# A change to a kernel

A Trainium2 kernel in raw Bass. Each change is traced through the code before it is run; then its result is given, and at the end why.

## The inputs

From the reference program:

~~~python
D_MODEL = 1024
BATCH = 1
SEQ = 256
DEPTH = 2
CTX_LEN = 256
GRID_W = 64
N_HEADS = 8
HEAD_DIM = 64
V_DIM = 2 * HEAD_DIM
QK_W = N_HEADS * 2 * HEAD_DIM
ATTN_WIDTH = N_HEADS * V_DIM
N_FGROUPS = 4
FGROUP_DIM = 128
FOURIER_WIDTH = N_FGROUPS * FGROUP_DIM
F_OFF = 2 * QK_W + ATTN_WIDTH
G_OFF = F_OFF + FOURIER_WIDTH
IN_WIDTH = G_OFF + 2 * D_MODEL
D_FF = 2816
AXIS_DIM = HEAD_DIM // 2
ROPE_BASE = 10000.0
Q_BLOCK = 128
N_MOD = 9
EPS = 1e-6
DEPTH_2 = 1
HEAD_DIM_A = 64
WIDTH_A = D_MODEL // 2
N_HEADS_A = WIDTH_A // HEAD_DIM_A
HEAD_DIM_B = 64
WIDTH_B = D_MODEL // 2
N_HEADS_B = WIDTH_B // HEAD_DIM_B
CONV_K = 5
CHUNK = 64
N_DIR = 2
N_GROUPS = 4
EXPERTS_PER_GROUP = 8
N_EXPERTS = N_GROUPS * EXPERTS_PER_GROUP
TOP_K = 2
D_EXPERT = D_MODEL // 4
N_MOD_2 = 6
NEG_INF = -1e30
SPLIT_WIDTHS = (3 * WIDTH_A, WIDTH_A, 2 * N_DIR * N_HEADS_A,
                2 * WIDTH_B, WIDTH_B, WIDTH_B, 2 * N_DIR * N_HEADS_B, 2 * D_MODEL)
D_IN = sum(SPLIT_WIDTHS)
def setup_inputs(seed=0):
    out = dict(first_inputs(seed))
    for name, value in second_inputs(seed + 1).items():
        if name != "x":
            out[name + "_2"] = value
    return out
def setup_inputs(seed=0):
    import zlib
    import numpy as np
    out = dict(_drawn_inputs(seed))
    spreads = {}
    factors = {'b_mod': 3.855,
     'b_gate': 8.0,
     'lam_params': 3.078,
     'subln_g': 2.938,
     'ada_b_2': 4.746,
     'norm_mix_g_2': 8.0,
     'norm_ffn_g_2': 8.0,
     'gdn_norm_g_2': 8.0,
     'mlstm_i_bias_2': 64.0,
     'mlstm_f_bias_2': 3.054,
     'mlstm_norm_g_2': 64.0,
     'final_norm_g_2': 8.107}
    for name, (base, spread) in spreads.items():
        noise = np.random.default_rng([zlib.crc32(name.encode()), seed]).standard_normal(out[name].shape)
        drawn = base * np.exp(spread * noise) if base else spread * noise
        out[name] = __import__('jax').numpy.asarray(drawn.astype(out[name].dtype))
    for name, factor in factors.items():
        out[name] = (out[name] * factor).astype(out[name].dtype)
    return out
~~~

## The kernel

This version passes the check below. Parts that the changes do not touch are left out, as marked.

~~~python
import itertools
import math
from contextlib import ExitStack
import numpy as np
import concourse.bass as bass
from concourse import mybir
ALU = mybir.AluOpType
ACT = mybir.ActivationFunctionType
AX = mybir.AxisListType
F32 = mybir.dt.float32
F32R = mybir.dt.float32r
D = 1024
# ... lines 13 to 43 left out
    for half, pos in ((0, t // 64), (1, t % 64)):
# ... lines 45 to 89 left out
LAT = [(0, 256)]
# ... lines 91 to 103 left out
class Tally:
    def __init__(self, sem, book):
        self.sem, self.book, self.n = sem, book, 0
    def inc(self, *event, by=1):
        self.n += by
        if event:
            self.mark(*event)
        return self.sem, by
    def mark(self, *event):
        assert event not in self.book, event
        self.book[event] = (self.sem.name, self.n)
    def now(self):
        return self.sem, self.n
# ... lines 117 to 119 left out
        for load in loads:
# ... lines 121 to 133 left out
    for half in range(2):
# ... lines 135 to 153 left out
        for load in loads:
# ... lines 155 to 172 left out
UNIT = 2048
UNITS = 19
QUADS = [("first", 0), ("first", 1), ("first", 2), ("beyond", 0), ("first", 3), ("beyond", 1), ("first", 4), ("beyond", 2),
         ("first", 5), ("beyond", 3), ("first", 6), ("first", 7)]
FOURS = len(QUADS)
def slots_of(p):
    kind, n = QUADS[p]
    return range(4 * n, 4 * n + 4) if kind == "first" else range(MAIN + 4 * n, MAIN + 4 * n + 4)
# ... lines 181 to 209 left out
        for half in range(2):
# ... lines 211 to 264 left out
def program(nc, ws, cols_d, c0_d, c1_d, c2_d, c3_d, eup_d, edn_d, out_d, known):
    with ExitStack() as ctx:
        book = {}
        def sb(name, shape):
            return ctx.enter_context(nc.sbuf_tensor(name, shape, F32))
        sems = {}
        def tally(name):
            s = ctx.enter_context(nc.semaphore(name))
            sems[name] = s
            return Tally(s, book)
        def at(*event):
            name, value = known[event] if known else ("columns_in", 1)
            return sems[name], value
        columns_in = tally("columns_in")
        ident_in = tally("ident_in")
        x_in = tally("x_in")
        rope_in = tally("rope_in")
        consts2_in = tally("consts2_in")
# ... lines 283 to 288 stand in the diff
        hi_done = tally("act_high_parts")
        low_done = tally("dve_low_parts")
        act = tally("act_results")
        dve = tally("dve_results")
        modsum = tally("dve_adaln_steps")
        extra_full = [tally(f"extra{i}_full") for i in range(UNITS)]
        masks = tally("pool_masks")
        mirrored = tally("pool_mirrored")
        X = sb("X", [128, 8, 512])
        wr = [sb(f"wr{i}", [128, SLOTW]) for i in range(SLOTS)]
        arena = (nc.sbuf_base + 31) // 32 * 32
        U = sb("U", [128, 8, 512])
# ... lines 301 to 303 left out
        CC = sb("CC", [128, NC0])
        K = sb("K", [128, NCOL])
        M = sb("M", [128, 2, 2, 72])
# ... lines 307 to 311 left out
        RS = sb("RS", [128, 512])
        st = sb("st", [128, 64])
        eps = sb("eps", [128, 1])
# ... lines 315 to 319 left out
        ps_tiles = [ctx.enter_context(nc.psum_tensor(f"ps{i}", [128, 512], F32)) for i in range(7)]
        NB = ctx.enter_context(nc.psum_tensor("nb", [128, 512], F32))
# ... lines 322 to 340 left out
        ident, ones, bones = CC[:, 0:128], CC[:, 128:256], CC[:, 256:384]
# ... lines 342 to 366 left out
        def split_tiles(sets, u):
            src = raw_tile(u)
# ... lines 369 to 394 left out
        def high_parts(e, sp, new=None):
            for n in sp.to_make() if new is None else new:
                event, load, q, first, last = sp.units[n]
                if first:
                    e.wait_ge(*at("loaded", load))
                free = sp.free_before(n)
                if free is not None:
                    e.wait_ge(*at(*free))
                e.copy(sp.tiles(n)[0], raw_tile(sp.units[n])).then_inc(*hi_done.inc("high", event))
        def low_parts(e, sp, new=None):
            for n in sp.to_make() if new is None else new:
# ... lines 406 to 408 left out
                e.tensor_tensor(lv, raw_tile(sp.units[n]), hv.bitcast(F32), ALU.subtract).then_inc(*low_done.inc("low", event))
# ... lines 410 to 424 left out
        def pe_cond_row(e, at_f, c, x):
# ... lines 426 to 431 left out
            i.then_inc(*sums.inc("cond spread", at_f, c, x))
        def act_cond_row(e, at_f, c, x):
            e.wait_ge(*at("cond spread", at_f, c, x))
# ... lines 435 to 440 left out
        def dve_mods(e, mods, n, l, f):
            for load, c, q, first, last in mods.take(n):
                ch = load[-1]
                w = weights(load).rearrange("p (q d) -> p q d", q=4)
                if first:
                    e.wait_ge(*at("loaded", load))
                    e.wait_ge(*at("cond row", spread_at(l, f, c), c, 1))
                e.wait_ge(*modsum.now())
                to = M2[:, 4 * ch + q:4 * ch + q + 1] if load[0] == "ada" else M[:, load[1], c, 4 * ch + q:4 * ch + q + 1]
                e.scalar_tensor_tensor(out=ACC[:, :], in0=w[:, q, :], scalar=1.0, in1=cb_rows[c], op0=ALU.mult, op1=ALU.mult,
                                       accum_out=to).then_inc(*modsum.inc())
# ... lines 452 to 463 left out
        def pe_mod_rows(e, ch):
# ... lines 465 to 469 left out
            e.wait_ge(*at("loaded", load))
# ... lines 471 to 476 left out
        def pe_mod_cols(e, ch):
# ... lines 478 to 482 left out
            i.then_inc(*sums.inc("mod turned", ch))
# ... lines 484 to 486 left out
        def dve_mod_cols(e, ch):
            b = psum.of("mod cols", ch)
            e.wait_ge(*at("mod turned", ch))
# ... lines 490 to 492 left out
        def pe_begin(e):
# ... lines 494 to 502 left out
            i.then_inc(*sums.inc("stats", "load"))
# ... lines 504 to 508 left out
        def act_begin(e):
# ... lines 510 to 517 left out
            for k in range(8):
                e.activation(first_squares[k], X[:, k, :], ACT.Square).then_inc(*act.inc("square", "load", k))
            e.wait_ge(*at("eps"))
# ... lines 521 to 548 left out
        def dve_first_norm(e, name, segs, gain, scale, sp):
# ... lines 550 to 556 left out
            def low(k):
# ... lines 558 to 590 left out
        def act_square(e, prev, k, T, gain=None):
# ... lines 592 to 602 left out
            e.activation(q[:, 0:T], X[:, k, 0:T], ACT.Square).then_inc(*act.inc("square", prev, k))
        def act_root_table(e):
            e.activation(st[:, 56:57], eps[:, :], ACT.Sqrt).then_inc(*act.inc())
        def dve_square_sum(e, prev, k, T):
# ... lines 607 to 611 left out
            e.tensor_tensor(RS[:, 0:T], RS[:, 0:T], rot.of("square sum", prev, k)[:, 0:T], ALU.add).then_inc(
                *dve.inc("square sum", prev, k))
        def pe_stats(e, prev, T, nb_free):
# ... lines 615 to 624 left out
            i.then_inc(*sums.inc("stats", prev))
        def pe_means(e, prev, T, nb_free):
# ... lines 627 to 630 left out
            e.matmul(NB[:, 0:T], ones, rot.of("stats", prev)[:, 0:T], start=False, stop=True, skip_group_check=True).then_inc(
                *sums.inc("stats", prev))
            sums.mark("stats", prev, 0)
        def act_inverse_root(e, name, prev, T):
            e.wait_ge(*at("stats", prev))
            e.activation(NB[:, 0:T], NB[:, 0:T], ACT.Ln, scale=1.0 / D, bias=eps[:, :]).then_inc(*act.inc())
            e.wait_ge(*act.now())
            e.activation(NB[:, 0:T], NB[:, 0:T], ACT.Exp, scale=-0.5).then_inc(*act.inc("spread", name))
        def dve_gains(e, segs, gain, scale, ks=slice(0, 8)):
# ... lines 640 to 644 left out
        def act_square_half(e, prev, k, c):
# ... lines 646 to 655 left out
            e.activation(q[:, lo:hi], X[:, k, lo:hi], ACT.Square).then_inc(*act.inc("square", prev, k, c))
        def dve_square_sum_half(e, prev, held, k, c):
# ... lines 658 to 660 left out
            e.tensor_tensor(RS[:, lo:hi], RS[:, lo:hi], rot.of("square sum", prev, k)[:, lo:hi], ALU.add).then_inc(
# ... lines 662 to 664 left out
        def pe_means_first(e, prev, nb_free):
# ... lines 666 to 669 left out
            e.matmul(NB[:, 0:256], ones, rot.of("stats", prev)[:, 0:256], start=False, stop=True, skip_group_check=True).then_inc(
                *sums.inc("stats", prev, 0))
        def pe_means_second(e, prev, held, name):
# ... lines 673 to 680 left out
            e.matmul(b[:, 0:256], ones, rot.of("stats", prev)[:, 256:512], start=False, stop=True,
                     skip_group_check=True).then_inc(*sums.inc("stats", prev, 1))
# ... lines 683 to 686 left out
        def act_roots(e, name, prev, c):
            b = norm_bank(name, c)
            e.wait_ge(*at("stats", prev, c))
            e.activation(b, b, ACT.Ln, scale=1.0 / D, bias=eps[:, :]).then_inc(*act.inc())
            e.wait_ge(*act.now())
            e.activation(b, b, ACT.Exp, scale=-0.5).then_inc(*act.inc("spread", name, c))
        def unsplit(k, lo, hi):
            return BIG[:, 4096 + 512 * k + lo:4096 + 512 * k + hi]
        def act_u_high(e, name, c, shift, k):
            lo, hi = BOTH[c]
            e.wait_ge(*at("scaled", name, c, k))
            e.activation(UH[:, k, lo:hi], unsplit(k, lo, hi), ACT.Identity, bias=shift[:, c, k:k + 1]).then_inc(
                *act.inc("u high", name, c, k))
        def dve_scaled(e, name, c, k):
            lo, hi = BOTH[c]
            if k == 0:
                e.wait_ge(*at("spread", name, c))
# ... lines 704 to 800 left out
        def pe_first_halves(e, name, first, means, between):
            def part(g, c, k):
                unit, wh, wl, b, old = first[g]
                lo, hi = BOTH[c]
                if (c, k) == (0, 0):
                    if old:
                        e.wait_ge(*at(*old))
                    e.wait_ge(*at("low", unit))
# ... lines 809 to 829 left out
        def act_norm_u(e, name, prev, shift):
            act_inverse_root(e, name, prev, 256)
            for k in range(8):
                e.wait_ge(*at("scaled", name, k))
                e.activation(U[:, k, 0:256], U[:, k, 0:256], ACT.Identity, bias=shift[:, 0, k:k + 1],
                             scale=AB[:, 0, k:k + 1]).then_inc(*act.inc("u", name, k))
        def dve_norm_u(e, name, gain, scale):
            dve_gains(e, LAT, gain, scale)
            e.wait_ge(*at("spread", name))
            for k in range(8):
                e.tensor_tensor(U[:, k, 0:256], X[:, k, 0:256], NB[:, 0:256], ALU.mult).then_inc(*dve.inc("scaled", name, k))
# ... lines 841 to 847 stand in the diff
                    dve.mark("u", name, k)
        def pe_pair_means(e, name, prev):
            e.wait_ge(*at("scaled", prev[:3], 7))
            e.wait_ge(*at("square sum", prev, 6))
            small = eps[:, 0:1].to_broadcast([128, 128])
            e.matmul(NB[:, 256:512], ones, RS[:, 256:512], start=True, stop=False, skip_group_check=True)
            e.matmul(NB[:, 256:512], small, RS[:, 0:256], start=False, stop=False, skip_group_check=True)
            e.wait_ge(*at("square", prev, 7))
            last = rot.of("stats", prev)
            e.matmul(NB[:, 256:512], ones, last[:, 256:512], start=False, stop=False, skip_group_check=True)
            e.matmul(NB[:, 256:512], small, last[:, 0:256], start=False, stop=True, skip_group_check=True).then_inc(
                *sums.inc("pair sums", name))
            e.wait_ge(*at("spread", name))
            e.matmul(NB[:, 0:256], ones, RS[:, 0:256], start=True, stop=False, skip_group_check=True)
            e.matmul(NB[:, 0:256], ones, last[:, 0:256], start=False, stop=True, skip_group_check=True).then_inc(
                *sums.inc("stats", prev))
        def act_norm_pair(e, name, prev, shift):
            e.wait_ge(*at("pair sums", name))
            e.wait_ge(*at("eps squared"))
            e.activation(NB[:, 256:512], NB[:, 256:512], ACT.Ln, scale=1.0 / D, bias=st[:, 57:58]).then_inc(*act.inc())
            e.wait_ge(*act.now())
            e.activation(RS[:, 256:512], NB[:, 256:512], ACT.Exp, scale=-0.5).then_inc(*act.inc("spread", name))
# ... lines 870 to 873 left out
            e.wait_ge(*at("stats", prev))
            e.activation(NB[:, 0:256], NB[:, 0:256], ACT.Ln, scale=1.0 / D, bias=eps[:, :]).then_inc(*act.inc())
            e.wait_ge(*act.now())
            e.activation(NB[:, 0:256], NB[:, 0:256], ACT.Exp, scale=-0.5).then_inc(*act.inc("first spread", name))
        def dve_norm_pair(e, name, first_gain, gain, scale):
# ... lines 879 to 881 left out
            e.wait_ge(*at("spread", name))
            for k in range(8):
                e.tensor_tensor(U[:, k, 0:256], X[:, k, 0:256], RS[:, 256:512], ALU.mult).then_inc(*dve.inc("scaled", name, k))
        def dve_first_block_out(e, first_gain, i):
            if i == 0:
                e.wait_ge(*at("first spread", "nmix"))
            for k in (2 * i, 2 * i + 1):
                e.scalar_tensor_tensor(out=X[:, k, 0:256], in0=X[:, k, 0:256], scalar=first_gain[:, k:k + 1],
                                       in1=NB[:, 0:256], op0=ALU.mult, op1=ALU.mult).then_inc(*dve.inc())
            yield
        def dve_add_x(e, name, j, b, gate, segs):
            for c, (lo, hi) in enumerate(segs):
                i = e.scalar_tensor_tensor(out=X[:, j, lo:hi], in0=b[:, lo:hi], scalar=gate[:, c, j:j + 1],
                                           in1=X[:, j, lo:hi], op0=ALU.mult, op1=ALU.add)
                i.then_inc(*dve.inc())
            dve.mark("x", name, j)
# ... lines 898 to 912 left out
        def pe_ffn(e, l, f, prev, segs, nb_free):
# ... lines 914 to 925 left out
            def first_products(g, k):
                unit, wh, wl, b, old = first[g]
                if k == 0:
                    if old:
                        e.wait_ge(*at(*old))
                    e.wait_ge(*at("low", unit))
# ... lines 932 to 960 left out
            for half in range(2):
                for p in range(0 if half else 2, 11):
                    for x in range(2):
# ... lines 964 to 967 left out
                        e.wait_ge(*at("low", unit))
# ... lines 969 to 973 left out
                for j in range(8 - len(held)):
# ... lines 975 to 977 left out
                    for part, (k0, k1) in enumerate(((0, 8), (8, 11))):
                        unit, wh, wl = sp.use()
                        e.wait_ge(*at("low", unit))
# ... lines 981 to 987 left out
                for c in range(2 if held else 0):
                    lo, hi = BOTH[c]
                    for j, uses in zip(held, parts):
# ... lines 991 to 993 left out
                        for (unit, wh, wl), (k0, k1) in zip(uses, ((0, 8), (8, 11))):
                            if not c:
                                e.wait_ge(*at("low", unit))
# ... lines 997 to 1045 left out
        def dve_ffn(e, l, f, prev, segs, add=None):
# ... lines 1047 to 1054 left out
            gain, scale = col(f"g{l}", 8 * i, 8), ml[:, :, (3 * i + 1) * 8:(3 * i + 2) * 8]
# ... lines 1056 to 1062 left out
            def low(half, p):
# ... lines 1064 to 1126 left out
        def in_splits(l):
            free = [("out", l, 0, 1, j, part, "used") for j in (6, 7) for part in range(2)]
            return Splits(mix_units(l, "in"), [FS[3]] + [FS[i] for i in MIX_SETS[l]], AHEAD["in"], free, 1)
        def gate_splits(l):
# ... lines 1131 to 1133 left out
            free = [("score", l, n, 1, 1) for n in done]
# ... lines 1135 to 1317 left out
        def act_mixer(e, l, prev):
# ... lines 1319 to 1329 left out
            for n, qk in enumerate((1, 0)):
                for h in range(8):
# ... lines 1332 to 1337 left out
                    by = 1.0 if qk else -0.125
# ... lines 1339 to 1604 left out
        INV = big(4096, 32, 128)
        uv_at = off[0]
        uv = big(2048, 2, 2, 512)
        SP = big(2048, 4, 512)
# ... lines 1609 to 1620 left out
        turned = [blocks, system]
# ... lines 1622 to 1626 left out
        CTE = CA[:, 1608:1992].rearrange("p (t x) -> p t x", t=2)
        CTB = CA[:, 1352:1608].rearrange("p (t a x) -> p t a x", t=2, a=2)
# ... lines 1629 to 1646 left out
        m2 = M2[:, :].rearrange("p (a c k) -> p a c k", c=1, k=8)
# ... lines 1648 to 1784 left out
        def act_row_high(e, tag, parts, src, p=slice(0, 64)):
            e.copy(parts[p, :], src[p, :]).then_inc(*act.inc("row high", tag))
        def dve_row_low(e, tag, parts, src, p=slice(0, 64)):
# ... lines 1788 to 1881 left out
        def act_gdn_logs(e, c):
            e.wait_ge(*at("head sums", c))
            e.activation((LNK, LNQ)[c][0:64, :], psum.of("head log", c)[0:64, 0:256], ACT.Ln, scale=(1.0, 64.0)[c],
                         bias=(eps, eps64)[c][0:64, :]).then_inc(*act.inc("head log", c))
# ... lines 1886 to 1952 left out
        def dve_blocks(e, h):
# ... lines 1954 to 1956 left out
            to = blocks.rearrange("p (y a) -> p a y", a=32)[:, 4 * h:4 * h + 4, :].rearrange("p (d t) y -> p d t y", d=2)
# ... lines 1958 to 1983 left out
        def inverse_places(dr, g):
            p = slice(32 * g, 32 * g + 32)
            to = INV[p, :, p].rearrange("p (h d t) i -> p h d t i", d=2, t=2)[:, :, dr]
            src = turned[dr][p, :].rearrange("p (i h d t) -> p h d t i", h=8, d=2, t=2)[:, :, dr]
# ... lines 1988 to 2039 left out
        def dve_rhs(e, h):
# ... lines 2041 to 2043 left out
            for x, (src, o) in enumerate(((vtok, 64), (ktok, 0))):
                to = halves_of(r)[:, :, x, :].rearrange("p (d t) e -> p d t e", d=2)
                by = CTE[:, :, o + h:o + h + 33:32].rearrange("p t d -> p d t").unsqueeze(3).to_broadcast([128, 2, 2, 64])
# ... lines 2047 to 2102 left out
        def act_solve(e):
            for n in range(11):
                if n in (1, 2, 4, 6, 8):
                    act_conv(e, "mlstm", 3 + n // 2)
                if n >= 4 and n % 2 == 0:
                    f = (n - 4) // 2
                    e.wait_ge(*at("solved", f))
                    to = uv[:, :, :, 128 * f:128 * f + 128].rearrange("p d t (r e) -> p (d t) r e", r=2)
# ... lines 2111 to 2553 left out
        def act_log_exp(e):
            e.preload_act_table_set("natural_log_exp_and_others")
# ... lines 2556 to 2674 left out
        def act_mlstm(e):
# ... lines 2676 to 2678 left out
            for h in range(8):
# ... lines 2680 to 2684 left out
                for dr in range(2):
                    for tt in range(2):
                        o = dr * 256 + tt * 128
                        e.activation(r[:, o:o + 128], b[:, o:o + 128], ACT.Exp,
                                     bias=CTB[:, tt, 0, 32 * dr + h:32 * dr + h + 1]).then_inc(*act.inc())
# ... lines 2690 to 2707 left out
            for f in range(4):
# ... lines 2709 to 2714 left out
                e.activation(r[:, 0:256], hbT[:, f, :], ACT.Square).then_inc(*act.inc("b square", f))
# ... lines 2716 to 2718 left out
                e.activation(r[:, 256:512], psum.of("b root", f)[:, 256:512], ACT.Ln, scale=1.0 / 64, bias=eps[:, :]).then_inc(
                    *act.inc())
                e.wait_ge(*act.now())
                e.activation(r[:, 256:512], r[:, 256:512], ACT.Exp, scale=-0.5).then_inc(*act.inc("b root", f))
# ... lines 2723 to 2785 left out
        def pe_merge(e):
            for j in range(8):
                pe_branch(e, 1, j)
            for c in range(2):
                load = ("wout2", c)
                w = weights(load).rearrange("p (k n) -> p k n", k=8)
                e.wait_ge(*at("loaded", load))
# ... lines 2793 to 2832 left out
        def small(*shape):
# ... lines 2834 to 2847 left out
        count, extra, upto, before = (small(32) for _ in range(4))
# ... lines 2849 to 2857 left out
        acc_bank = [ps_tiles[i] for i in range(4)]
# ... lines 2859 to 2864 left out
        places = [(wr[last[3]][:, UNIT:2 * UNIT], ("slot free", loads[-5]))]
# ... lines 2866 to 2877 left out
        place_of, free_with = {}, {}
        free = [(m, place[1]) for m, place in enumerate(places)]
        for load in eloads:
            m = next(i for i, (x, event) in enumerate(free) if load[1] < MAIN or x != in_x)
            place_of[load], free_with[load] = free.pop(m)
            if place_of[load] not in once:
                free.append((place_of[load], ("slot free", load)))
        issue_order = sorted(range(len(eloads)), key=lambda i: (late.get(i, i), i in late))
        def up_weights(n, h, k):
            t = places[place_of["eup", n, h]][0]
            if place_of["eup", n, h] == in_x:
                return t[:, 2 * k:2 * k + 2, :]
            return t.rearrange("p (k f) -> p k f", k=4)[:, k, :]
# ... lines 2891 to 2898 stand in the diff
                kind, n, h = load
                if n >= MAIN:
                    continue
# ... lines 2902 to 2910 stand in the diff
                kind, n, h = load
                if n < MAIN:
                    continue
                e.wait_ge(*at(*free_with[load]))
                src = eup_d.rearrange("r (h w) -> (r h) w", h=2) if kind == "eup" else edn_d
                o = (16 * h if kind == "eup" else 32) + n - MAIN
                e.indirect_dma_start(places[place_of[load]][0], None, src,
                                     bass.IndirectOffsetOnAxis(ap=extra_ids[:, o:o + 1], axis=0),
                                     bounds_check=8191 if kind == "eup" else 4095, oob_is_err=False).then_inc(
                                         *extra_full[place_of[load]].inc("loaded", load, by=16))
# ... lines 2921 to 2955 left out
        def dve_router(e):
# ... lines 2957 to 2960 left out
            e.wait_ge(*at("router turned"))
# ... lines 2962 to 2975 left out
            for x in range(4):
                e.wait_ge(*at("by token", x))
                e.tensor_tensor(UTL[:, x, :], psum.of("by token low", x)[:, :], UTH[:, x, :].bitcast(F32), ALU.subtract).then_inc(
# ... lines 2979 to 3015 left out
            e.tensor_reduce(ca, place, AX.X, ALU.max).then_inc(*dve.inc())
            step(e, e.tensor_reduce(cb, place, AX.X, ALU.add))
            step(e, e.tensor_tensor(cb, cb, ca, ALU.subtract))
            for tt in range(2):
                step(e, e.tensor_scalar(RS[:, :], iota, ca[:, tt, :], None, ALU.is_equal))
                for n in range(4):
                    c = 128 * QUADS.index(("beyond", n))
                    e.scalar_tensor_tensor(out=PM[:, tt, c:c + 128], in0=iota[:, 128 * n:128 * n + 128], scalar=cb[:, tt, :],
                                           in1=RS[:, 128 * n:128 * n + 128], op0=ALU.is_equal, op1=ALU.add).then_inc(*dve.inc())
# ... lines 3025 to 3027 left out
        def act_router(e):
            for x in range(4):
                e.wait_ge(*at("u turned", x))
                e.copy(UTH[:, x, :], psum.of("by token low", x)[:, :]).then_inc(*act.inc("by token", x))
            e.wait_ge(*at("group exponents"))
            e.activation(ex4, t4, ACT.Exp).then_inc(*act.inc())
            e.wait_ge(*at("runner up"))
            e.activation(ex, ex, ACT.Exp).then_inc(*act.inc("runner up exp"))
        def pe_router(e):
# ... lines 3037 to 3041 left out
            e.wait_ge(*at("loaded", load))
# ... lines 3043 to 3047 left out
            def by_token(x):
# ... lines 3049 to 3054 left out
                i.then_inc(*moved.inc("u turned", x))
# ... lines 3056 to 3062 left out
            i.then_inc(*moved.inc("router turned"))
# ... lines 3064 to 3076 left out
        def pe_collect(e, g, n):
# ... lines 3078 to 3080 left out
            if n == 0:
                e.wait_ge(*at("slot rows", g))
            if g == 0 and n == 0:
                e.wait_ge(*at("by token", 3))
                e.wait_ge(*at("by token low", 3))
# ... lines 3086 to 3099 left out
        def pe_slot_weights(e, g):
# ... lines 3101 to 3109 left out
            i.then_inc(*sums.inc("slot weight sums", g))
        def dve_slot_weights(e, g):
            b = work_psum.of("slot weights", g)[:, 0:64].rearrange("p (a e) -> p a e", e=32)
            e.wait_ge(*at("slot weight sums", g))
            for a in range(2):
                kind, n = QUADS[2 * g + a]
                e.tensor_tensor(t64[:, a, :], b[:, a, :], own[:, n, :] if kind == "first" else theirs[:, n, :], ALU.mult).then_inc(
# ... lines 3117 to 3120 left out
        def pe_up(e, p, h):
# ... lines 3122 to 3126 left out
            for n in slots_of(p):
                e.wait_ge(*at("loaded", ("eup", n, h)))
            for k in range(4 * h, 4 * h + 4):
                if p % 2 == 0 and k % 2 == 0:
                    e.wait_ge(*at("collected", p // 2, k // 2))
                for x, n in enumerate(slots_of(p)):
# ... lines 3133 to 3136 left out
            for n in slots_of(p):
                sums.mark("slot free", ("eup", n, h))
        def pe_turn(e, p):
            b = up_psum.of("turned out", p)
            e.wait_ge(*at("act", p))
            for q in range(2):
                transp(e, b[:, 128 * q:128 * q + 128], act_rot.of("act turned", p)[:, 128 * q:128 * q + 128])
# ... lines 3144 to 3154 stand in the diff
                for q in range(2):
                    for x, n in enumerate(slots_of(p)):
                        o = 32 * x
# ... lines 3158 to 3168 stand in the diff
                for part in (OL, OH):
                    i = e.matmul(acc_bank[j // 2][:, o:o + 256], part[:, 128 * j:128 * j + 128], PT[p % 2][:, :],
                                 start=p == 0 and j % 2 == 0 and part is OL, stop=p == FOURS - 1 and part is OH,
# ... lines 3172 to 3180 stand in the diff
                pe_collect(e, 0, n)
            pe_slot_weights(e, 0)
            for g in range(FOURS // 2):
                a, b = 2 * g, 2 * g + 1
                pe_up(e, a, 0)
                pe_up(e, b, 0)
                pe_up(e, a, 1)
                if g:
                    pe_return(e, a - 1)
                pe_up(e, b, 1)
                pe_turn(e, a)
                if g < FOURS // 2 - 1:
                    pe_collect(e, g + 1, 0)
                    pe_collect(e, g + 1, 1)
                pe_down(e, a)
                pe_turn(e, b)
                if g < FOURS // 2 - 1:
                    pe_collect(e, g + 1, 2)
# ... lines 3199 to 3206 stand in the diff
                e.wait_ge(*at(*old))
            e.wait_ge(*at("up", p))
            e.activation(s[:, 0:256], up_psum.of("turned out", p)[:, 0:256], ACT.Silu).then_inc(*act.inc("silu", p))
        def act_turned(e, n):
            b = up_psum.of("turned out", n)
            e.wait_ge(*at("act turned", n))
            if n >= 2:
                e.wait_ge(*at("down", n - 2, 1))
            e.copy(actT[n % 2][:, :, :], b[:, 0:256].rearrange("p (q n) -> p q n", q=2)).then_inc(*act.inc("act T", n))
# ... lines 3216 to 3223 stand in the diff
                e.copy(OH[:, 512 * h:512 * h + 512], work_psum.of("out low", n, h)[:, :]).then_inc(*act.inc("out high", n, h))
        def act_experts(e):
            for n in range(4):
                collected(e, act, 0, n, e.copy)
            for g in range(FOURS // 2):
                a, b = 2 * g, 2 * g + 1
                act_silu(e, a)
                act_silu(e, b)
                act_turned(e, a)
                if g < FOURS // 2 - 1:
                    collected(e, act, g + 1, 0, e.copy)
                act_out(e, a)
# ... lines 3236 to 3260 stand in the diff
                                ALU.subtract).then_inc(*dve.inc("out low", n, h))
        def dve_experts(e):
            for g in range(FOURS // 2):
                a, b = 2 * g, 2 * g + 1
                dve_act(e, a)
                dve_act(e, b)
                if g < FOURS // 2 - 1:
                    collected(e, dve, g + 1, 1, e.tensor_copy)
                dve_out(e, a)
# ... lines 3270 to 3280 stand in the diff
            e.dma_start(K[:, :], cols_d).then_inc(*columns_in.inc("columns", by=16))
            e.dma_start(CC[:, :], c0_d).then_inc(*ident_in.inc("ident", by=16))
            o = 128 * 4096
            for n, load in enumerate(loads):
                if n == 0:
                    e.dma_start(X[:, :, :].rearrange("p a b -> p (a b)"), ws[0:128 * 4096].rearrange("(p w) -> p w", p=128)).then_inc(
                        *x_in.inc("x", by=16))
                if load == ("gates2",):
                    e.wait_ge(*at("x", ("ffn", 1, 1, 1), 7))
                    e.dma_start(CA[:, 0:NC2], c2_d).then_inc(*consts2_in.inc("consts2", by=16))
                if load == ("router",):
                    e.wait_ge(*at("mlstm out", 3))
                    e.dma_start(CA[:, 0:NC3], c3_d).then_inc(*consts3_in.inc("consts3", by=16))
                if n >= SLOTS:
                    e.wait_ge(*at("slot free", loads[n - SLOTS]))
# ... lines 3296 to 3299 left out
            for k, n in ((3, 4), (5, 2), (7, 2)):
                e.wait_ge(*at("u", "fin2", k))
                s = slice(k + 1 - n, k + 1)
                e.dma_start(out_d.rearrange("p (k t) -> p k t", k=8)[:, s, :], U[:, s, 0:256]).then_inc(*out_stored.inc(by=16))
            e.wait_ge(*out_stored.now())
        @block.tensor
        def _(e):
            pe_begin(e)
            pe_ffn(e, 0, 0, "load", BOTH, None)
            pe_mixer(e, 0, ("ffn", 0, 0, 1), ("ffn", 0, 0))
            pe_ffn(e, 0, 1, ("mix", 0), BOTH, ("mix", 0))
            pe_ffn(e, 1, 0, ("ffn", 0, 1, 1), BOTH, ("ffn", 0, 1))
            pe_mixer(e, 1, ("ffn", 1, 0, 1), ("ffn", 1, 0))
            pe_ffn(e, 1, 1, ("mix", 1), LAT, ("mix", 1))
            pe_second(e, ("ffn", 1, 1, 1))
# ... lines 3315 to 3321 stand in the diff
            act_ffn(e, 0, 0, "load", BOTH)
            act_mixer(e, 0, ("ffn", 0, 0, 1))
            act_ffn(e, 0, 1, ("mix", 0), BOTH)
            act_ffn(e, 1, 0, ("ffn", 0, 1, 1), BOTH)
            act_mixer(e, 1, ("ffn", 1, 0, 1))
            act_ffn(e, 1, 1, ("mix", 1), LAT, col("fin"))
            act_second(e, ("ffn", 1, 1, 1))
# ... lines 3329 to 3335 stand in the diff
            add = dve_ffn(e, 0, 0, "load", BOTH)
            add = dve_mixer(e, 0, ("ffn", 0, 0, 1), add)
            add = dve_ffn(e, 0, 1, ("mix", 0), BOTH, add)
            add = dve_ffn(e, 1, 0, ("ffn", 0, 1, 1), BOTH, add)
            dve_mixer(e, 1, ("ffn", 1, 0, 1), add)
            dve_ffn(e, 1, 1, ("mix", 1), LAT)
            dve_second(e, ("ffn", 1, 1, 1))
            dve_norm_u(e, "nffn", col("nffn"), m2[:, 4])
            dve_router(e)
            dve_experts(e)
            dve_last_norm(e, "fin2", col("fin2"))
# ... lines 3347 to 3364 left out
        return np.concatenate([x, c], axis=2).transpose(1, 0, 2)
# ... lines 3366 to 3396 left out
        for kind, base in ((0, 2048), (1, 2056), (2, 4128), (3, 4136)):
# ... lines 3398 to 3408 left out
def columns(I):
# ... lines 3410 to 3431 left out
    put("cvb", I["mlstm_conv_w_2"][0].reshape(5, 8, 128).transpose(2, 1, 0).reshape(128, 40))
    put("gdn", np.concatenate([I["gdn_norm_g_2"][0]] * 2)[:, None])
    put("mln", colv(I["mlstm_norm_g_2"][0]))
    put("fin2", colv(I["final_norm_g_2"]))
    zero, one = np.zeros((64, 1), np.float32), np.ones((64, 1), np.float32)
    top = [rows(I["gdn_a_log_2"][0]), rows(I["gdn_dt_bias_2"][0]), rows(I["mlstm_i_bias_2"][0]), one]
    low = [zero, zero, rows(I["mlstm_f_bias_2"][0]), -one]
    put("rows", np.concatenate([np.concatenate(top, axis=1), np.concatenate(low, axis=1)], axis=0))
    return o
WORDS = 110923776 - 32 * 128 * 6144
def kernel(**inputs):
    import concourse.bacc as _bacc
    from concourse.bass_utils import run_bass_kernel_spmd as _run
    I = {k: np.asarray(v) for k, v in inputs.items()}
    small = {"cols": columns(I)}
# ... lines 3447 to 3453 stand in the diff
        ws = nc.dram_tensor("ws", (WORDS,), F32, kind="ExternalInput").ap()
        aps = {k: nc.dram_tensor(k, v.shape, F32, kind="ExternalInput").ap() for k, v in small.items()}
        out = nc.dram_tensor("out", (128, 2048), F32, kind="ExternalOutput").ap()
        known, loads = program(nc, ws, aps["cols"], aps["c0"], aps["c1"], aps["c2"], aps["c3"], aps["eup"],
                               aps["edn"], out, known)
    w = np.empty((WORDS,), np.float32)
    n = 0
    for key in [("x",)] + loads:
        a = pack(key, I)
        w[n:n + a.size] = a.reshape(-1)
        n += a.size
    assert n == WORDS, n
    r = _run(nc, [{"ws": w, **small}], core_ids=[0])
    y = r.results[0]["out"].reshape(128, 8, 256).transpose(2, 1, 0).reshape(1, 256, 1024)
    return np.ascontiguousarray(y)
~~~

## The check

Each version is built for the chip and then run in the instruction-level simulator with its race detector on. The run must end, and the outputs must be finite and agree with the reference within bounds. A version can fail by a data race, a semaphore race, a deadlock, NaN or inf, wrong values, a read of memory that it has not written, or a refusal by the build. The simulator fills memory that was never written with NaN and refuses most reads of bytes that still belong to an earlier tile.

## Change 1, to the kernel above

~~~diff
--- before.py
+++ after.py
@@ -283,6 +283,7 @@
         consts3_in = tally("consts3_in")
         out_stored = tally("out_stored")
         slot_full = [tally(f"slot{i}_full") for i in range(SLOTS)]
+        half_full = [tally(f"half{i}_full") for i in range(4)]
         unit_full = [tally(f"unit{i}_full") for i in range(UNITS)]
         sums = tally("psum_sum_done")
         moved = tally("pe_reordered")
@@ -841,7 +842,7 @@
         def dve_last_norm(e, name, gain):
             e.wait_ge(*at("spread", name))
             for k in range(8):
-                i = e.scalar_tensor_tensor(out=U[:, k, 0:256], in0=X[:, k, 0:256], scalar=gain[:, k:k + 1], in1=NB[:, 0:256],
+                i = e.scalar_tensor_tensor(out=U[:, k, 0:256], in0=X[:, k, 0:256], scalar=gain[:, k:k + 1], in1=RS[:, 0:256],
                                            op0=ALU.mult, op1=ALU.mult)
                 i.then_inc(*dve.inc())
                 if k in (3, 5, 7):
@@ -2891,8 +2892,8 @@
         def down_weights(n, q, h):
             t = places[place_of["edn", n, 0]][0]
             if place_of["edn", n, 0] == in_x:
-                return t[:, 4 * q + 2 * h:4 * q + 2 * h + 2, :]
-            return t.rearrange("p (q d) -> p q d", q=2)[:, q, 512 * h:512 * h + 512]
+                return t[:, 4 * h + 2 * q:4 * h + 2 * q + 2, :]
+            return t.rearrange("p (h q d) -> p h q d", h=2, q=2)[:, h, q, :]
         def sp_expert_loads(e):
             for i in issue_order:
                 load = eloads[i]
@@ -2902,9 +2903,20 @@
                 e.wait_ge(*at(*free_with[load]))
                 m = place_of[load]
                 src = eup_d[128 * n:128 * n + 128, UNIT * h:UNIT * h + UNIT] if kind == "eup" else edn_d[128 * n:128 * n + 128, :]
+                to = places[m][0]
                 if m == in_x:
                     src = src.rearrange("p (a b) -> p a b", b=256)
-                e.dma_start(places[m][0], src).then_inc(*unit_full[m].inc("loaded", load, by=16))
+                if kind == "edn" and n in slots_of(FOURS - 1):
+                    to, src = (to[:, 0:4, :], src[:, 0:4, :]) if len(to.shape) == 3 else (to[:, 0:1024], src[:, 0:1024])
+                e.dma_start(to, src).then_inc(*unit_full[m].inc("loaded", load, by=16))
+            for n in slots_of(FOURS - 1):
+                m = place_of["edn", n, 0]
+                to, src = places[m][0], edn_d[128 * n:128 * n + 128, 1024:2048]
+                if len(to.shape) == 3:
+                    to, src = to[:, 4:8, :], src.rearrange("p (a b) -> p a b", b=256)
+                else:
+                    to = to[:, 1024:2048]
+                e.dma_start(to, src).then_inc(*half_full[n % 4].inc("loaded", ("edn", n, 1), by=16))
         def pool_expert_loads(e):
             e.wait_ge(*at("extra experts"))
             for load in eloads:
@@ -3144,11 +3156,11 @@
             for tt, r in enumerate(slot_rows(p)):
                 i = transp(e, b[:, 256 + 128 * tt:384 + 128 * tt], r)
             i.then_inc(*moved.inc("act turned", p))
-        def pe_down(e, p):
+        def pe_down(e, p, hs=(0, 1)):
             for n in slots_of(p):
-                e.wait_ge(*at("loaded", ("edn", n, 0)))
+                e.wait_ge(*at("loaded", ("edn", n, hs[0] if p == FOURS - 1 else 0)))
             e.wait_ge(*at("act T", p))
-            for h in range(2):
+            for h in hs:
                 b, old = work_psum.take("out low", p, h)
                 if old:
                     e.wait_ge(*at(*old))
@@ -3158,11 +3170,12 @@
                         i = e.matmul(b[o:o + 32, :], actT[p % 2][:, q, o:o + 32], down_weights(n, q, h),
                                      start=q == 0, stop=q == 1, skip_group_check=True)
                 i.then_inc(*sums.inc("down", p, h))
-            for n in slots_of(p):
-                sums.mark("slot free", ("edn", n, 0))
-        def pe_return(e, p):
+            if hs[-1]:
+                for n in slots_of(p):
+                    sums.mark("slot free", ("edn", n, 0))
+        def pe_return(e, p, js=range(8)):
             e.wait_ge(*at("turned out", p))
-            for j in range(8):
+            for j in js:
                 if j % 4 == 0:
                     e.wait_ge(*at("out low", p, j // 4))
                 o = (j % 2) * 256
@@ -3172,9 +3185,7 @@
                                  skip_group_check=True)
                 if p == FOURS - 1 and j % 2:
                     i.then_inc(*sums.inc("all returned", j // 2))
-            if p == FOURS - 1:
-                sums.mark("returned", p)
-            else:
+            if p < FOURS - 1:
                 i.then_inc(*sums.inc("returned", p))
         def pe_experts(e):
             for n in range(4):
@@ -3199,8 +3210,14 @@
                     pe_collect(e, g + 1, 3)
                     pe_slot_weights(e, g + 1)
                 pe_return(e, a)
-                pe_down(e, b)
-            pe_return(e, b)
+                if g < FOURS // 2 - 1:
+                    pe_down(e, b)
+            pe_down(e, b, (0,))
+            pe_return(e, b, range(4))
+            pe_down(e, b, (1,))
+            pe_last_stats(e, range(4))
+            pe_return(e, b, range(4, 8))
+            pe_last_stats(e, range(4, 8))
         def act_silu(e, p):
             s, old = act_rot.take("act turned", p)
             if old:
@@ -3216,8 +3233,8 @@
             if n >= 2:
                 e.wait_ge(*at("returned", n - 2))
             e.copy(PT[n % 2][:, :], b[:, 256:512]).then_inc(*act.inc("turned out", n))
-        def act_out(e, n):
-            for h in range(2):
+        def act_out(e, n, hs=range(2)):
+            for h in hs:
                 e.wait_ge(*at("down", n, h))
                 if n:
                     e.wait_ge(*at("returned", n - 1))
@@ -3236,25 +3253,37 @@
                 act_turned(e, b)
                 if g < FOURS // 2 - 1:
                     collected(e, act, g + 1, 2, e.copy)
-                act_out(e, b)
-            act_log_exp(e)
-            for j in range(8):
-                e.wait_ge(*at("x", "moe", j))
-                e.activation(squares[j], X[:, j, 0:256], ACT.Square).then_inc(*act.inc("square", "moe", j))
+                if g < FOURS // 2 - 1:
+                    act_out(e, b)
+            for h in range(2):
+                act_out(e, b, (h,))
+                if h == 0:
+                    act_log_exp(e)
+                for j in range(4 * h, 4 * h + 4):
+                    e.wait_ge(*at("x", "moe", j))
+                    e.activation(squares[j], X[:, j, 0:256], ACT.Square).then_inc(*act.inc("square", "moe", j))
         squares = [(BIG[:, 8192 + 256 * j:8448 + 256 * j]) for j in range(8)]
-        def pe_last_stats(e):
-            e.wait_ge(*at("out low", FOURS - 1, 1))
-            for j in range(8):
+        root_bank = ps_tiles[4]
+        def pe_last_stats(e, js):
+            if js[0] == 0:
+                e.wait_ge(*at("turned out", FOURS - 2))
+            for j in js:
                 e.wait_ge(*at("square", "moe", j))
-                i = e.matmul(NB[:, 0:256], ones, squares[j], start=j == 0, stop=j == 7, skip_group_check=True)
-            i.then_inc(*sums.inc("stats", "moe"))
+                i = e.matmul(root_bank[:, 0:256], ones, squares[j], start=j == 0, stop=j == 7, skip_group_check=True)
+            if js[-1] == 7:
+                i.then_inc(*sums.inc("stats", "moe"))
+        def act_last_root(e):
+            e.wait_ge(*at("stats", "moe"))
+            e.activation(root_bank[:, 0:256], root_bank[:, 0:256], ACT.Ln, scale=1.0 / D, bias=eps[:, :]).then_inc(*act.inc())
+            e.wait_ge(*act.now())
+            e.activation(RS[:, 0:256], root_bank[:, 0:256], ACT.Exp, scale=-0.5).then_inc(*act.inc("spread", "fin2"))
         def dve_act(e, p):
             s = act_rot.of("act turned", p)
             e.wait_ge(*at("silu", p))
             e.scalar_tensor_tensor(out=s[:, 0:256], in0=up_psum.of("turned out", p)[:, 256:512], scalar=cw[:, p:p + 1],
                                    in1=s[:, 0:256], op0=ALU.mult, op1=ALU.mult).then_inc(*dve.inc("act", p))
-        def dve_out(e, n):
-            for h in range(2):
+        def dve_out(e, n, hs=range(2)):
+            for h in hs:
                 b = work_psum.of("out low", n, h)
                 e.wait_ge(*at("out high", n, h))
                 e.tensor_tensor(OL[:, 512 * h:512 * h + 512], b[:, :], OH[:, 512 * h:512 * h + 512].bitcast(F32),
@@ -3270,11 +3299,14 @@
                 if g < FOURS // 2 - 1:
                     collected(e, dve, g + 1, 3, e.tensor_copy)
                     dve_slot_weights(e, g + 1)
-                dve_out(e, b)
-            for j in range(8):
-                if j % 2 == 0:
-                    e.wait_ge(*at("all returned", j // 2))
-                dve_add_x(e, "moe", j, acc_bank[j // 2][:, (j % 2) * 256:(j % 2) * 256 + 256], m2[:, 5], LAT)
+                if g < FOURS // 2 - 1:
+                    dve_out(e, b)
+            for h in range(2):
+                dve_out(e, b, (h,))
+                for j in range(4 * h, 4 * h + 4):
+                    if j % 2 == 0:
+                        e.wait_ge(*at("all returned", j // 2))
+                    dve_add_x(e, "moe", j, acc_bank[j // 2][:, (j % 2) * 256:(j % 2) * 256 + 256], m2[:, 5], LAT)
         block = ctx.enter_context(nc.Block())
         @block.sync
         def _(e):
@@ -3315,7 +3347,6 @@
             pe_means(e, "mix2", 256, "nmix")
             pe_router(e)
             pe_experts(e)
-            pe_last_stats(e)
         @block.scalar
         def _(e):
             act_begin(e)
@@ -3329,7 +3360,7 @@
             act_norm_u(e, "nffn", "mix2", m2[:, 3])
             act_router(e)
             act_experts(e)
-            act_inverse_root(e, "fin2", "moe", 256)
+            act_last_root(e)
         @block.vector
         def _(e):
             dve_begin(e)
@@ -3447,7 +3478,7 @@
     small["c0"], small["c1"], small["c2"], small["c3"] = consts()
     up = np.concatenate([I["w_gate_2"][0], I["w_up_2"][0]], axis=2).reshape(32, 8, 128, 512)
     small["eup"] = np.ascontiguousarray(up.transpose(0, 2, 1, 3)).reshape(4096, 4096)
-    small["edn"] = np.ascontiguousarray(I["w_down_2"][0].reshape(32, 2, 128, 1024).transpose(0, 2, 1, 3)).reshape(4096, 2048)
+    small["edn"] = np.ascontiguousarray(I["w_down_2"][0].reshape(32, 2, 128, 2, 512).transpose(0, 2, 3, 1, 4)).reshape(4096, 2048)
     known = None
     for _ in range(2):
         nc = _bacc.Bacc("TRN2", target_bir_lowering=False, num_devices=1, dynamic_dma_scratch_size=4096)
~~~

### Trace

1. Hunks in order.
- Four tallies `half_full` are added.
- `dve_last_norm` takes `RS[:, 0:256]` as in1 instead of NB.
- `down_weights` swaps the q and h order.
- The SP loads split the edn transfer of the last quad. The first 1024 columns go in the old order, and the second halves follow after all other loads on `half_full[n % 4]`.
- `pe_down` takes `hs` and `pe_return` takes `js`. The mark ("returned", 11) goes away.
- `pe_experts`, `act_experts` and `dve_experts` interleave the tail by halves.
- The last statistics move from NB to `ps_tiles[4]`, and the root lands in RS.
- The host `edn` packing changes. The PE, ACT and DVE blocks call the new forms.

2. Packing. `reshape(32, 2, 128, 2, 512).transpose(0, 2, 3, 1, 4)` gives expert, p, h, q, d, so a row's column is 1024h + 512q + d. The 2-D view `"p (h q d) -> p h q d"` with h=2, q=2 has d = 512 and reads exactly that. For the in_x place the row is eight blocks of 256, and block (1024h + 512q)/256 = 4h + 2q. `t[:, 4 * h + 2 * q:4 * h + 2 * q + 2, :]` names that block, [128,2,256] in size. At h=1, q=1 it is 6:8. The Pool gathers whole rows of the same `edn_d`, so the beyond experts follow the same layout. Each product still receives the same 512 values per q and h.

3. Split loads. `QUADS[11]` is ("first", 7), so `slots_of(11)` is 28..31 and `n % 4` gives 0,1,2,3, one semaphore each with a single increment of 16. First half: `to[:, 0:1024]` from `src[:, 0:1024]`, or blocks 0:4 for X, where src is already rearranged. Second half: 1024:2048, or blocks 4:8 with a [128,4,256] source. Shapes agree. Is the 3-D test the same as in_x? The old line rearranged the source only for `m == in_x`, so every other place took a 2-D source.

4. Does the late second half overwrite a tenant? SP passed `e.wait_ge(*at(*free_with[load]))` for ("edn", n, 0) before it issued the first half, and the second half is later on the same sequencer. The prior tenant is therefore finished. Could a later load take the place back? Its free event would be ("slot free", ("edn", n, 0)) of the last quad. The order of `eloads` is left out, but that mark follows the final down product, and loads that waited for it would have nothing left to feed. The two halves write disjoint bytes.

5. Waits in `pe_down`. For p = 11, hs = (0,) waits ("edn", n, 0) and hs = (1,) waits ("edn", n, 1). Both events are in the book once. For p = 0 or 6, `hs[0] if p == FOURS - 1 else 0` gives 0 and both halves come in one transfer. `if hs[-1]` is false for (0,) and true for (1,) and (0, 1), so the slot-free mark is made once per slot. No duplicate meets the assertion in `mark`.

6. Removed event ("returned", 11). Printed waiters are `("returned", n - 2)` and `("returned", n - 1)`, at most 10. `if p < FOURS - 1` still increments for 10. No printed line asks for 11.

7. Order of the tail, run by hand.
- PE: turn 11, return 10, down(11,0), return j 0..3, down(11,1), stats 0..3, return j 4..7, stats 4..7.
- ACT: turned 11, out(11,0), table preload, squares 0..3, out(11,1), squares 4..7, root.
- DVE: out(11,0), add x 0..3, out(11,1), add x 4..7, last norm.

Is there a cycle? ACT out(11,0) needs down(11,0) and returned 10, both earlier on PE. Return j=0 needs out low (11,0) from DVE, which needs out high (11,0). Squares 0..3 need x 0..3, which need all returned 0 and 1, given at j=1 and j=3. Down(11,1) waits for loads, act T 11 and its bank's old tenant. The last group has no collect, so that tenant is an output of quad 10 or the (11,0) output, and both are consumed without help from this step. Out(11,1) on ACT stands behind squares 0..3, which need nothing past j=3. Stats 0..3 need those squares. Return j=4 needs out low (11,1), whose down was issued before. The chain closes with no circle.

8. OH and OL. ACT writes `OH[:, 512:1024]` for h=1, and PE's reads for j 0..3 lie in columns 0:512. These are disjoint. The write for h=1 also waits for returned 10, so quad 10's reads are over.

9. Accumulator banks. DVE reads `acc_bank[0]` and `acc_bank[1]` after all returned 0 and 1. PE then writes work banks, `ps_tiles[4]` and `acc_bank[2..3]`. The PSUM page's collision rule needs a shared bank and quadrant, and there is none here. j//2 = 2 and 3 are read only after their own events.

10. `root_bank = ps_tiles[4]`. The accumulators hold 0..3. Which rotation holds 4 is left out. The guard `at("turned out", FOURS - 2)` fits an up bank of an even quad. For that bank the readers are silu 10, dve act 10 (PE waited "act" 10 in `pe_turn`), act T 10 and turned out 10, the last on ACT, whose queue is strict FIFO. All are finished. Quad 11, the next take, would sit in the other bank, and the old NB tail waited for the down output, so NB belongs to the work rotation. If 4 were a work bank, stats could hit (11,1); no printed line settles that. Down products and returns use other banks, so the open group started at j=0 keeps its bits, and 4..7 add with start False.

11. Root. Ln goes in place, waits on `act.now()`, then Exp writes RS. PSUM to SBUF is legal for ACT. DVE waits ("spread", "fin2"), which ACT increments once under that name, and reads RS from SBUF. RS was last used by DVE in `dve_slot_weights` of the last group, before the tail. `stats moe` comes after squares 7, so RS is quiet.

12. Early squares. Before, squares waited for returns that followed both down products. Now squares 0..3 can write `BIG[:, 8192:9216]` before down(11,1) reads weights, actT, and do write it before return j≥4 reads PT and OH. Does any of these lie there? The places list and the small buffers in BIG are left out. The printed lines show places in `wr` and X only. All collect readers are done by then. This stays the one new overlap with no printed closer.

13. Table. `act_log_exp` is preloaded before out(11,1), but its copy is a filler function, present in every set by the ScalarE page, and all Silu calls are earlier.

14. Weighing. Indexing, counts, events and order all hold. The riskiest accesses are the early squares in BIG and `ps_tiles[4]`. The second is closed by the wait on ("turned out", 10) if it is the even up bank. The first rests on unseen placement. The forecast is a pass, with a data race as the remaining risk.

Verdict before the run: it passes the check (chance of passing: 75 in 100).

### Result

The version passed the check. It also gave the right result on a Trainium2 chip.

## Why change 1 passed

A near version failed with a semaphore race:

~~~text
SemaphoreRace: PE (I-15653) waits for semaphore $122 unit11_full >= 48, which can be met by SP (I-647) (incremented it to 48) and also by SP (I-654) (incremented it to 64): on hardware the wait may pass after either.
~~~

From that version to this one:

~~~diff
--- before.py
+++ after.py
@@ -284,4 +284,5 @@
         out_stored = tally("out_stored")
         slot_full = [tally(f"slot{i}_full") for i in range(SLOTS)]
+        half_full = [tally(f"half{i}_full") for i in range(4)]
         unit_full = [tally(f"unit{i}_full") for i in range(UNITS)]
         sums = tally("psum_sum_done")
@@ -2916,5 +2917,5 @@
                 else:
                     to = to[:, 1024:2048]
-                e.dma_start(to, src).then_inc(*unit_full[m].inc("loaded", ("edn", n, 1), by=16))
+                e.dma_start(to, src).then_inc(*half_full[n % 4].inc("loaded", ("edn", n, 1), by=16))
         def pool_expert_loads(e):
             e.wait_ge(*at("extra experts"))
~~~

The easiest place to break was the split edn load. Each of experts 28 to 31 now arrives by two SP transfers, and `pe_down(e, b, (0,))` waits for the first alone. The second is issued after all the other loads, with no wait for the first to land. It counts on `half_full[n % 4]`, indices 0 to 3, one increment of 16 each, so no other transfer can meet either wait.

The near version put the second half on `unit_full[m]`. Its message fits that line: PE waits for `unit11_full >= 48`, SP I-647 brings it to 48 and I-654 to 64. I-654 is likely the second half. The DMA page of the Trainium skill gives the rule: a DMA's increment is made of up to 16 engine completions, and two DMAs in flight on one semaphore can fill each other's count. A wait for 48 could pass before the first half has landed. The message states the rule too.

The interleaved tail also holds: returns for `range(4)` need only the first half of OH and OL, and down for half 1 is issued on PE before the stats that wait for the squares.

The trace in hindsight. The forecast was right. Step 3 decided it: "one semaphore each with a single increment of 16". It counted correctly but did not name the hazard of two transfers on one semaphore. Steps 4 (load order), 10 (which rotation holds `ps_tiles[4]`, and NB's rotation) and 12 (what lies in BIG at 8192 to 9216) rested on left-out lines or a guess. The pass settles steps 10 and 12 for the race detector: no conflict was reported there. The chip run gave the right result, which shows no harm in that run.

To carry over. When one load is split into two DMAs and a consumer waits for the first alone, check that the second, if it can be in flight at once, increments a different semaphore.
